# A change to a kernel

A Trainium2 kernel in raw Bass for eight cores. Each change is traced through the code before it is run; then its result is given, and at the end why.

## The inputs

From the reference program:

~~~python
D_MODEL = 1024
BATCH = 8
SEQ = 2048
DEPTH = 4
GRID_W = 64
CTX_LEN = 256
N_MIXERS = 3
Q_BLOCK = 128
ROPE_THETA = 10000.0
EPS = 1e-6
N_MOD = 6
FFN_HIDDEN = -(-(8 * D_MODEL) // (3 * 256)) * 256
CONV_WIDTH = 3
GQA_HEAD_DIM = 128
GQA_HEADS = D_MODEL // GQA_HEAD_DIM
GQA_KV_HEADS = max(GQA_HEADS // 4, 1)
GQA_GROUP = GQA_HEADS // GQA_KV_HEADS
GQA_SCALE = GQA_HEAD_DIM ** -0.5
MLA_HEADS = D_MODEL // 128
MLA_NOPE = 128
MLA_ROPE = 64
MLA_V = 128
MLA_KV_RANK = D_MODEL // 4
MLA_Q_RANK = 3 * MLA_KV_RANK
MLA_SCALE = (MLA_NOPE + MLA_ROPE) ** -0.5
N_A = (DEPTH + 2) // 3
N_B = (DEPTH + 1) // 3
N_C = DEPTH // 3
def setup_inputs(seed: int = 0) -> dict:
    key = jax.random.key(seed)
    ks = iter(jax.random.split(key, 40))
    D = D_MODEL
    f32 = jnp.float32
    def w(shape, fan_in, mult=1.0):
        return jax.random.normal(next(ks), shape, f32) * (mult * fan_in ** -0.5)
    def gain(shape):
        return 1.0 + 0.02 * jax.random.normal(next(ks), shape, f32)
    return {
        'x': jax.random.normal(next(ks), (BATCH, SEQ, D), f32),
        'c': jax.random.normal(next(ks), (BATCH, D), f32),
        'ctx': jax.random.normal(next(ks), (BATCH, CTX_LEN, D), f32),
        'c_ctx': jax.random.normal(next(ks), (D,), f32),
        'ada_w': w((DEPTH, D, N_MOD * D), D, 0.5),
        'ada_b': 0.02 * jax.random.normal(next(ks), (DEPTH, N_MOD * D), f32),
        'norm1_g': gain((DEPTH, D)),
        'norm2_g': gain((DEPTH, D)),
        'ffn_w1': w((DEPTH, D, FFN_HIDDEN), D),
        'ffn_w3': w((DEPTH, D, FFN_HIDDEN), D),
        'ffn_w2': w((DEPTH, FFN_HIDDEN, D), FFN_HIDDEN),
        'conv_w_in': w((N_A, D, 3 * D), D),
        'conv_w': w((N_A, CONV_WIDTH, D), CONV_WIDTH),
        'conv_w_out': w((N_A, D, D), D),
        'gqa_wq': w((N_B, D, GQA_HEADS * GQA_HEAD_DIM), D),
        'gqa_wk': w((N_B, D, GQA_KV_HEADS * GQA_HEAD_DIM), D),
        'gqa_wv': w((N_B, D, GQA_KV_HEADS * GQA_HEAD_DIM), D),
        'gqa_q_norm': gain((N_B, GQA_HEAD_DIM)),
        'gqa_k_norm': gain((N_B, GQA_HEAD_DIM)),
        'gqa_wo': w((N_B, GQA_HEADS * GQA_HEAD_DIM, D), GQA_HEADS * GQA_HEAD_DIM),
        'mla_w_dq': w((N_C, D, MLA_Q_RANK), D),
        'mla_q_norm': gain((N_C, MLA_Q_RANK)),
        'mla_w_uq': w((N_C, MLA_Q_RANK, MLA_HEADS * (MLA_NOPE + MLA_ROPE)), MLA_Q_RANK),
        'mla_w_dkv': w((N_C, D, MLA_KV_RANK + MLA_ROPE), D),
        'mla_kv_norm': gain((N_C, MLA_KV_RANK)),
        'mla_w_ukv': w((N_C, MLA_KV_RANK, MLA_HEADS * (MLA_NOPE + MLA_V)), MLA_KV_RANK),
        'mla_wo': w((N_C, MLA_HEADS * MLA_V, D), MLA_HEADS * MLA_V),
        'final_g': gain((D,)),
    }
~~~

## The kernel

This version passes the check below. Parts that the changes do not touch are left out, as marked.

~~~python
import contextlib
import numpy as np
import ml_dtypes
import concourse.bass as bass
import concourse.mybir as mybir
from concourse.bass_utils import run_bass_kernel_spmd
F32 = mybir.dt.float32
BF16 = mybir.dt.bfloat16
AF = mybir.ActivationFunctionType
ALU = mybir.AluOpType
D = 1024
NT = 2304
NCTX = 256
SEQ = 2048
# ... lines 15 to 17 left out
TCH = [(0, 256), (256, 512), (768, 512), (1280, 512), (1792, 512)]
# ... lines 19 to 21 left out
NW = 6
VP = 130
FGROUPS = [list(range(0, 8)), list(range(8, 15)), list(range(15, 22))]
# ... lines 25 to 30 stand in the diff
def h_base(l, s):
    return 8 if (l, s) >= (2, 1) else 0
def u_at(l, c, n):
# ... lines 34 to 51 left out
    def up(self, event):
        n = self.n
        self.n += 1
        self.where[event] = (n // self.SPAN, n % self.SPAN + 1)
        return (self.sems[n // self.SPAN] if self.sems else None, 1)
    def at(self, event):
        if not self.sems:
            return (None, 0)
        i, v = self.where[event]
        return (self.sems[i], v)
class Waiter:
# ... lines 63 to 65 left out
    def wait_ge(self, sem, value):
        if value > 0 and self.met.get(id(sem), 0) < value:
            self.e.wait_ge(sem, value)
            self.met[id(sem)] = value
class Slots:
# ... lines 71 to 74 left out
    def take(self, left_by, among=None):
        among = tuple(among) if among is not None else tuple(range(self.n))
# ... lines 77 to 79 left out
        before = self.left[i]
        self.left[i] = left_by
        return i, before
class Quiet:
    def wait_ge(self, *a, **k):
        return self
# ... lines 86 to 92 stand in the diff
        self.loads = []
        self.bank = Slots(8)
        self.tf = Slots(3)
        self.tb = Slots(4)
        self.ob = Slots(2)
        self.pp = Slots(3)
# ... lines 99 to 107 stand in the diff
        self.squared = set()
        self.sq_by = {}
# ... lines 110 to 112 left out
        self.mod_done = {l: 0 for l in range(DEPTH)}
        self.build()
    def piece(self, kind, **k):
# ... lines 116 to 126 stand in the diff
    def ps(self, left_by, among=None):
        return self.bank.take(left_by, among if among is not None else self.MAIN)
    def ps2(self, left_by, firsts):
        b, bf = self.bank.take(left_by, firsts)
# ... lines 131 to 133 left out
    def spawn(self, line, gen, delay=0):
        self.side[line].append([gen, self.clock + delay])
        return gen
    def step(self, line, early=True):
        q = self.side[line]
        while q:
            if not early and q[0][1] > self.clock:
                return False
            try:
                q[0][1] = self.clock + (next(q[0][0]) or 0)
                return True
            except StopIteration:
                q.pop(0)
        return False
    def pump(self, k=1, lines=("next", "val", "out", "mod"), early=True):
        for got in range(k):
            for i in range(len(lines)):
                self.turn += 1
                if self.step(lines[self.turn % len(lines)], early):
                    break
            else:
                return got
        return k
    def complete(self, line, gen=None):
# ... lines 158 to 175 stand in the diff
        self.piece("sq", l=l, s=s, n=n, c=c, eng=eng)
        self.sq_by[(l, s, n, c)] = (eng, "sq", l, s, n, c)
# ... lines 178 to 183 stand in the diff
                    yield
            yield
        ss = self.ps(("dve", "hm") + key + (7,), self.FILL)
        self.piece("nss", l=l, s=s, n=n, ss=ss, sq=[self.sq_by[key + (c,)] for c in range(8)])
        yield
        self.need_mod(l, 3 * s + 1)
        self.piece("nr", l=l, s=s, n=n, ss=ss)
        for c in range(0, 8, 2):
            it = self.piece("nap", l=l, s=s, n=n, c=c, ss=ss)
            it["tm"] = [self.tf.take(("act", "h") + key + (c + q,)) for q in range(2)]
# ... lines 194 to 199 stand in the diff
                self.norm_begun.add((l, s, n))
                self.spawn("out", self.gen_norm(l, s, n))
    def need_norm(self, l, s, n):
        while (l, s, n) not in self.norm_done:
            self.step("out")
# ... lines 205 to 212 left out
    def ffn(self, l, chunks, then):
        early, late = self.split(l, 1, chunks)
        if l + 1 < DEPTH:
            self.spawn("mod", self.gen_mod(l + 1))
        else:
            self.piece("diag")
        for gi, grp in enumerate(FGROUPS):
# ... lines 220 to 230 left out
            first = 2 if gi == 0 and early and late else 0
# ... lines 232 to 245 left out
            for pi, pchunks in enumerate(passes):
                for d in range(8):
                    wt = self.load_w(("ffn_w2", l, grp[0] * 128, d * 128), len(grp) * 128, 128)
                    for n in pchunks:
# ... lines 250 to 257 left out
                        if pi == 1:
                            self.pump(1 if l + 1 < DEPTH else 2, ("out",))
                    if pi == 0:
                        self.pump(1)
                while pending:
                    self.square(*pending.pop(0))
                if pi == 0 and gi == 2:
                    if l + 1 < DEPTH:
                        self.spawn_norms(l + 1, 0, [n for n in pchunks if n in then])
                    else:
                        for n in pchunks:
                            self.spawn("out", self.gen_final(n))
    def conv(self, l, chunks):
        j = l // 3
        early, late = self.split(l, 0, chunks)
        self.need_mod(l, 1)
        self.piece("cpad", l=l)
# ... lines 275 to 281 stand in the diff
            it["px"] = self.ps(("act", "xs") + key)
# ... lines 283 to 288 stand in the diff
            it["pb"] = self.ps(("dve", "z") + key)
            it["a0"] = self.tf.take(("dve", "a1") + key)
            it["a1"] = self.tf.take(("dve", "a2") + key)
            it["a2"] = self.tf.take(("dve", "z") + key)
            ws[0]["last"] = ("pe", "pb") + key
            if n % 2 == 0:
                self.pump(1)
        def begin(c, ws):
            if 0 in chunks:
                u(c, 0, ws)
                z(c, 0, ws)
# ... lines 300 to 308 left out
        first = 0
        if l == 3:
            first = 2
# ... lines 312 to 342 left out
    def attn(self, l, chunks, heads, rate):
# ... lines 344 to 351 left out
        for i in range(len(stream) + KV_LAG):
# ... lines 353 to 366 left out
            if i >= KV_LAG:
# ... lines 368 to 370 left out
                self.piece("pv", l=l, h=h, n=n, p=p, pp=done[i - KV_LAG], v=heads[h]["v"], obf=obf,
                           first=p == 0, last=p == pairs - 1)
# ... lines 373 to 386 left out
        it = self.piece("otr", l=l, h=h, n=n, o=oslot, plane=plane)
# ... lines 388 to 411 left out
    def gen_pnr(self, l, who, wt, gcol, plane, order=(1, 2, 3, 4, 0)):
# ... lines 413 to 434 left out
        for i in range(len(order) + 1):
# ... lines 436 to 442 left out
            yield 1
    def rope_piece(self, l, who, n, rows, src, plane, ready, rm):
        key = (l, who, n)
        it = self.piece("rope", l=l, who=who, n=n, rows=rows, src=src, plane=plane, ready=ready, rm=rm)
        it["b"] = self.ps(("dve", "rb") + key, self.side_banks)
        it["ta"] = self.tf.take(("dve", "rope") + key)
        it["tb"] = self.tf.take(("dve", "rope") + key)
    def gen_gv(self, l, g, wt, groups):
        for j0, nj in groups:
            for j in (j0, j0 + nj - 1):
                self.need_norm(l, 0, chunk_of(j * 128))
            it = self.piece("gv", l=l, g=g, j0=j0, nj=nj, w=wt)
            it["b"] = self.ps(("act", "gv", l, g, j0), self.side_banks)
            wt["last"] = ("pe", "gv", l, g, j0)
            yield
# ... lines 458 to 463 stand in the diff
        def make(h):
            def gen():
                wq = self.load_w(("gqa_wq", 0, 0, h * 128), D, 128)
                yield from self.gen_pnr(l, ("q", h), wq, VOFF["gqn"], QP[h % 4])
# ... lines 468 to 470 left out
        wk0, wv0, wq0, wk1, wv1 = [self.load_w(x, D, 128) for x in (
            ("gqa_wk", 0, 0, 0), ("gqa_wv", 0, 0, 0), ("gqa_wq", 0, 0, 0), ("gqa_wk", 0, 0, 128), ("gqa_wv", 0, 0, 128))]
        for order, groups in (((1, 2, 0), GVG[:3]), ((3, 4), GVG[3:])):
            for line, who, wt, g, plane in (("next", ("k", 0), wk0, "gkn", 8), ("alt", ("q", 0), wq0, "gqn", QP[0]),
                                            ("next", ("k", 1), wk1, "gkn", 9)):
                self.spawn(line, self.gen_pnr(l, who, wt, VOFF[g], plane, order))
            for g, wt in ((0, wv0), (1, wv1)):
                self.spawn("val", self.gen_gv(l, g, wt, groups))
            while self.side["next"] or self.side["alt"] or self.side["val"]:
                self.pump(1, ("next", "out", "alt", "val"))
        self.attn(l, chunks, heads, 1.0)
    def gen_mla_head(self, l, h, chunks, kv, q):
        par = h % 2
        if q:
            wt = self.load_w(("mla_w_uq", 0, 0, h * 192), 768, 128)
            for n in chunks:
                while h >= 3 and ((h - 3) // 2, n) not in self.projected:
                    self.step("out")
                it = self.piece("mk", l=l, h=h, n=n, w=wt, src=tuple(range(8, 14)), plane=self.mla_q(h), what="Q",
                                ready=("dve", "lat", l, 0, 5, n))
# ... lines 491 to 510 left out
        if kv:
            wt = self.load_w(("mla_w_ukv", 0, 0, h * 256), 256, 256)
            for n in ALL5:
                it = self.piece("mk", l=l, h=h, n=n, w=wt, src=(14, 15), plane=par, what="K",
                                ready=("dve", "lat", l, 1, 1, n))
# ... lines 516 to 525 left out
    def mla(self, l, chunks):
# ... lines 527 to 530 left out
        for which, (wname, cols, base, gcol, parts) in enumerate((
                ("mla_w_dq", 6, 8, VOFF["mqn"], ([n for n in early if n], late)), ("mla_w_dkv", 2, 14, VOFF["mkvn"], (ALL5,)))):
# ... lines 533 to 556 left out
        wt = self.load_w(("mla_w_dkv", 0, 0, 256), D, 64)
# ... lines 558 to 573 left out
        self.spawn("next", heads[0]["make"]())
        self.complete("next")
        self.attn(l, chunks, heads, 1.34)
    def gen_final(self, n):
        ss = self.ps(("act", "rstd", n), self.FILL)
        self.piece("fss", n=n, ss=ss)
        yield
        for t in range(4):
            for half in range(2):
                it = self.piece("fx", n=n, t=t, half=half)
                eng = "act" if half == 0 else "dve"
                it["b"] = self.ps((eng, "fo", n, half, t), self.FILL if n < 3 else None)
                it["o"] = self.fo.take(("out", n, half, t))
                yield
    def build(self):
        for j in range(3):
# ... lines 590 to 601 stand in the diff
            if kind == 0:
                self.conv(l, chunks)
            elif kind == 1:
# ... lines 605 to 608 left out
        for n in (3, 4):
            self.spawn("out", self.gen_final(n))
        self.complete("out")
def _rope_tables():
    rows = np.repeat(np.arange(SEQ // 64, dtype=np.float32), 64)
    cols = np.tile(np.arange(64, dtype=np.float32), SEQ // 64)
# ... lines 615 to 630 left out
def _consts():
    ident = np.eye(128, dtype=np.float32)
# ... lines 633 to 646 left out
class Program:
    def __init__(self):
# ... lines 649 to 658 left out
        self.wd = {
# ... lines 660 to 671 left out
            "mla_w_dkv": inp("mla_w_dkv", [1, D, 320]),
            "mla_w_ukv": inp("mla_w_ukv", [1, 256, 2048]),
            "mla_wo": inp("mla_wo", [1, D, D]),
        }
        self.out = nc.dram_tensor("out", [SEQ, D], F32, kind="ExternalOutput").ap()
# ... lines 677 to 679 left out
    def up(self, *event):
        return self.tally[event[0]].up(event)
    def at(self, event):
        if event is None:
            return (None, 0)
        return self.tally[event[0]].at(event)
    def pl(self, i, n):
        t0, sz = TCH[n]
# ... lines 688 to 694 stand in the diff
    def vt(self, i):
        return self.VT[:, i:i + 1]
    def sp_program(self, e):
        w = Waiter(e)
        e.dma_start(out=self.ident[:], in_=self.ident_d).then_inc(self.s_const, 16)
        e.dma_start(out=self.CB[:], in_=self.cb_d).then_inc(self.s_const, 16)
        for it in self.plan.order:
            k = it["kind"]
            if k == "vec":
                j = it["j"]
                e.dma_start(out=self.VST[:, j, :], in_=self.vecs[j * 128:(j + 1) * 128, :]).then_inc(self.s_vec[j], 16)
            elif k == "xin":
                j = it["j"]
# ... lines 708 to 716 stand in the diff
                    w.wait_ge(*self.at(("dve", "rc", 1, ("q", 7), 4)))
                for u in range(2):
# ... lines 719 to 727 left out
        for slot in sorted(self.out_n):
            w.wait_ge(self.s_out[slot], self.out_n[slot])
    def at_out(self, event):
        if event is not None and event[0] == "out":
# ... lines 732 to 736 left out
    def pool_program(self, e):
        w = Waiter(e)
        for ld in self.plan.loads:
            name, i, r0, c0 = ld["src"]
# ... lines 741 to 746 stand in the diff
        ones = self.CB[:, 0, :]
        w.wait_ge(self.s_const, 32)
        def weights(ld):
            w.wait_ge(self.s_w[ld["slot"]], ld["val"])
            return self.wv(ld)
        for it in self.plan.order:
            k = it["kind"]
            if k == "vec":
# ... lines 755 to 758 left out
                e.transpose(self.PS[b][:, 0:128], self.VST[:, j, :], self.ident[:]).then_inc(*self.up("pe", "vec", j))
            elif k == "xin":
                j = it["j"]
                w.wait_ge(self.s_x[j % 4], 16 * (j // 4 + 1))
                for half in range(2):
                    b, bf = it["b%d" % half]
# ... lines 765 to 780 stand in the diff
                b, bf = it["ss"]
                w.wait_ge(*self.at(bf))
                for c in range(8):
                    w.wait_ge(*self.at(it["sq"][c]))
                    m = e.matmul(self.PS[b][:, 0:sz], ones, self.pl(h_base(l, s) + c, n), start=c == 0, stop=c == 7)
                m.then_inc(*self.up("pe", "ss", l, s, n))
            elif k == "fss":
# ... lines 788 to 793 left out
                for t in range(4):
                    for c in range(8):
                        m = e.matmul(self.PS[b][:, t:t + 1], self.PL[:, 8 + c, t0 + t * 128:t0 + (t + 1) * 128], self.CB[:, 0, 0:1],
                                     start=t == 0 and c == 0, stop=t == 3 and c == 7, skip_group_check=True)
# ... lines 798 to 851 left out
            elif k == "proj":
# ... lines 853 to 855 left out
                w.wait_ge(*self.at(it["ready"]))
                w.wait_ge(*self.at(bf))
                np_ = len(it["planes"])
                for q, plane in enumerate(it["planes"]):
                    ld, row, col = it["ws"][q]
# ... lines 861 to 873 left out
            elif k == "pnr2":
# ... lines 875 to 879 left out
                e.matmul(self.PS[b][:, 0:sz], ones, self.TB[it["sq"][0]][:, 0:sz], start=True, stop=True).then_inc(*self.up("pe", "qss", l, who, n))
# ... lines 881 to 885 left out
            elif k == "rope":
                l, who, n, rows = it["l"], it["who"], it["n"], it["rows"]
                sz = TCH[n][1]
                b, bf = it["b"]
                w.wait_ge(*self.at(it["ready"]))
# ... lines 891 to 905 left out
            elif k == "s":
# ... lines 907 to 911 left out
                else:
                    w.wait_ge(*self.at(("act", "mk", l, h, "Q", n)))
                    w.wait_ge(*self.at(("dve", "rope", l, ("pe", h), n)))
# ... lines 915 to 918 left out
                for t in range(2):
# ... lines 920 to 923 left out
                    else:
                        w.wait_ge(*self.at(("act", "mk", l, h, "K", tn)))
                        w.wait_ge(*self.at(("dve", "rope", l, "kpe", tn) if tn else ("act", "mpe", l, "kpe", 0)))
# ... lines 927 to 930 left out
            elif k == "pv":
                l, h, n, p = it["l"], it["h"], it["n"], it["p"]
                sz = TCH[n][1]
                w.wait_ge(*self.at(("dve", "ones")))
# ... lines 935 to 957 left out
            elif k == "mk":
# ... lines 959 to 962 left out
                w.wait_ge(*self.at(it["ready"]))
# ... lines 964 to 1000 left out
            elif k == "latss":
# ... lines 1002 to 1004 left out
                if it["first"]:
                    w.wait_ge(*self.at(af))
                w.wait_ge(*self.at(("act", "latq", l, which, c, n)))
                e.matmul(self.PS[a][:, 0:sz], ones, self.TB[it["sq"]][:, 0:sz], start=it["first"], stop=it["last"]).then_inc(*self.up("pe", "latss", l, which, c, n))
    def act_program(self, e):
        w = Waiter(e)
        for it in self.plan.order:
            k = it["kind"]
            if k == "cond":
                w.wait_ge(*self.at(("dve", "vec", 0)))
                e.activation(self.condT[:, :, 0], self.VT[:, 0:8], AF.Silu).then_inc(*self.up("act", "cond0"))
                e.activation(self.condT[:, :, 1], self.VT[:, 8:16], AF.Silu).then_inc(*self.up("act", "cond"))
            elif k == "xin":
                j = it["j"]
                b = it["b1"][0]
# ... lines 1020 to 1031 stand in the diff
                    for ev in self.x_ready(l, s, n, c):
                        w.wait_ge(*self.at(ev))
                    t0, sz = TCH[n]
                    e.activation(self.pl(h_base(l, s) + c, n), self.XT[:, c, t0:t0 + sz], AF.Square).then_inc(*self.up("act", "sq", l, s, n, c))
            elif k == "nr":
# ... lines 1037 to 1041 left out
                e.activation(b, b, AF.Ln, scale=1.0 / D, bias=self.epsT[:, 0:1]).then_inc(*self.up("act", "ln", l, s, n))
                w.wait_ge(*self.at(("act", "ln", l, s, n)))
                e.activation(b, b, AF.Exp, scale=-0.5).then_inc(*self.up("act", "r", l, s, n))
            elif k == "nap":
# ... lines 1046 to 1052 stand in the diff
                    w.wait_ge(*self.at(("dve", "hm", l, s, n, c)))
                    e.activation(self.pl(h_base(l, s) + c, n), self.TF[it["tm"][q][0]][:, 0:sz], AF.Identity,
                                 scale=self.MOD[:, l, (3 * s + 1) * 8 + c, j:j + 1], bias=self.MOD[:, l, 3 * s * 8 + c, j:j + 1]).then_inc(*self.up("act", "h", l, s, n, c))
            elif k == "fss":
# ... lines 1057 to 1059 left out
                e.activation(b, b, AF.Ln, scale=1.0 / D, bias=self.epsT[:, 0:1]).then_inc(*self.up("act", "rln", n))
# ... lines 1061 to 1084 left out
            elif k == "cz":
# ... lines 1086 to 1092 left out
                e.activation(self.TF[slot][:, 0:sz], self.FP[:, o - 1:o - 1 + sz], AF.Copy,
                             scale=self.vt(VOFF["convw"] + (l // 3) * 24 + c)).then_inc(*self.up("act", "a0", l, c, n))
            elif k == "pnr1":
# ... lines 1096 to 1103 left out
                e.activation(self.TB[slot][:, 0:sz], self.PS[it["b"][0]][:, 0:sz], AF.Copy, scale=self.vt(it["gcol"])).then_inc(*self.up("act", "qg", l, who, n))
            elif k == "pnr2":
# ... lines 1106 to 1111 left out
                e.activation(rs, self.PS[it["b"][0]][:, 0:sz], AF.Ln, scale=1.0 / 128, bias=self.epsT[:, 0:1]).then_inc(*self.up("act", "qln", l, who, n))
# ... lines 1113 to 1119 left out
            elif k == "s":
# ... lines 1121 to 1126 left out
                e.activation(self.PP[slot][:, :, 0:sz], self.PSA[:, b:b + 2, 0:sz], AF.Exp, scale=it["scale"]).then_inc(*self.up("act", "p", l, h, n, p))
# ... lines 1128 to 1132 left out
            elif k == "mpe":
# ... lines 1134 to 1136 left out
                if n == 0:
                    e.activation(self.PL[0:64, 6, 0:sz], self.PS[it["b"][0]][0:64, 0:sz], AF.Copy).then_inc(*self.up("act", "mpe", l, who, n))
# ... lines 1139 to 1142 left out
            elif k == "lat":
# ... lines 1144 to 1150 left out
                e.activation(self.pl(it["plane"], n), self.PS[b][:, 0:sz], AF.Copy, scale=self.vt(it["gcol"])).then_inc(*self.up("act", "latc", l, which, c, n))
# ... lines 1152 to 1156 left out
    def act_rstd(self, e, w, b, summed, lnt, out, outf, nfeat, sz, evln, evr):
        slot, sf = lnt
# ... lines 1159 to 1161 left out
        e.activation(self.TF[slot][:, 0:sz], self.PS[b][:, 0:sz], AF.Ln, scale=1.0 / nfeat, bias=self.epsT[:, 0:1]).then_inc(*self.up(*evln))
# ... lines 1163 to 1167 left out
    def x_ready(self, l, s, n, c):
        if s == 0 and l == 0:
            j = (TCH[n][0] + TCH[n][1]) // 128 - 1
            return [("dve", "xin", j), ("act", "xin", j)]
        if s == 0:
            return [("dve", "f2", l - 1, 2, c, n)]
        return [("dve", "po", l, {0: 0, 1: 3, 2: 3}[l % 3], c, n)]
# ... lines 1175 to 1181 stand in the diff
                j = it["j"]
                w.wait_ge(*self.at(("pe", "vec", j)))
                e.tensor_copy(self.VT[:, j * 128:min(338, (j + 1) * 128)], self.PS[it["b"][0]][:, 0:min(128, 338 - j * 128)]).then_inc(*self.up("dve", "vec", j))
            elif k == "xin":
                j = it["j"]
# ... lines 1187 to 1202 stand in the diff
                    for ev in self.x_ready(l, s, n, c):
                        w.wait_ge(*self.at(ev))
# ... lines 1205 to 1216 left out
            elif k == "diag":
# ... lines 1218 to 1220 left out
                for c in range(8):
                    m = e.tensor_scalar(self.FP[:, c * 128:(c + 1) * 128], self.ident[:], self.vt(VOFF["fing"] + c), None, ALU.mult)
# ... lines 1223 to 1236 left out
                e.tensor_tensor(self.pl(8 - h_base(l, 1) + it["fi"], n), self.TF[it["s1"][0]][:, 0:sz], self.PS[it["p3"][0]][:, 0:sz], ALU.mult).then_inc(*self.up("dve", "g", l, f, n))
            elif k == "f2":
# ... lines 1239 to 1245 stand in the diff
                e.scalar_tensor_tensor(xa, self.PS[it["b"][0]][:, 0:sz], self.mod_gate(l, 1, d, n), xa, ALU.mult, ALU.add).then_inc(*self.up("dve", "f2", l, gi, d, n))
            elif k == "proj":
# ... lines 1248 to 1263 stand in the diff
            elif k == "cu":
                l, c, n = it["l"], it["c"], it["n"]
# ... lines 1266 to 1270 left out
                if p >= 0:
                    last = 0 if n == 0 else min(n + 1, 4)
                    w.wait_ge(*self.at(("act", "a0", l, p, last)))
                    w.wait_ge(*self.at(("dve", "z", l, p, last)))
                e.tensor_tensor(self.FP[:, o:o + sz], self.PS[it["pc"][0]][:, 0:sz], self.TF[it["xs"][0]][:, 0:sz], ALU.mult).then_inc(*self.up("dve", "u", l, c, n))
            elif k == "cz":
# ... lines 1277 to 1279 left out
                wc = VOFF["convw"] + (l // 3) * 24 + c
# ... lines 1281 to 1284 left out
                e.scalar_tensor_tensor(self.TF[a1][:, 0:sz], self.FP[:, o:o + sz], self.vt(wc + 8), self.TF[a0][:, 0:sz],
                                       ALU.mult, ALU.add).then_inc(*self.up("dve", "a1", l, c, n))
                w.wait_ge(*self.at(it["a2"][1]))
                w.wait_ge(*self.at(("dve", "a1", l, c, n)))
                e.scalar_tensor_tensor(self.TF[a2][:, 0:sz], self.FP[:, o + 1:o + 1 + sz], self.vt(wc + 16), self.TF[a1][:, 0:sz],
                                       ALU.mult, ALU.add).then_inc(*self.up("dve", "a2", l, c, n))
# ... lines 1291 to 1293 left out
            elif k == "pnr2":
# ... lines 1295 to 1311 left out
                e.tensor_tensor(self.QA[ta][:, 0:sz], self.QA[ta][:, 0:sz], self.TF[tb][:, 0:sz], ALU.add).then_inc(*self.up("dve", "rc", l, who, n))
            elif k == "pnr3":
# ... lines 1314 to 1316 left out
                w.wait_ge(*self.at(("dve", "rc" if n else "ra", l, who, n)))
                e.tensor_tensor(self.pl(it["plane"], n), self.QA[it["ta"]][:, 0:sz], self.RS[it["rs"]][:, 0:sz], ALU.mult).then_inc(*self.up("dve", "qn", l, who, n))
            elif k == "rope":
                l, who, n, rows = it["l"], it["who"], it["n"], it["rows"]
# ... lines 1321 to 1325 left out
                w.wait_ge(*self.at(it["ready"]))
                w.wait_ge(*self.at(taf))
                e.tensor_tensor(self.TF[ta][0:rows, 0:sz], self.TB[it["src"]][0:rows, 0:sz], self.TAB[0:rows, 0, c0:c0 + sz], ALU.mult).then_inc(*self.up("dve", "ra", l, who, n))
                w.wait_ge(*self.at(tbf))
                w.wait_ge(*self.at(("pe", "rot", l, who, n)))
                e.tensor_tensor(self.TF[tb][0:rows, 0:sz], self.PS[it["b"][0]][0:rows, 0:sz], self.TAB[0:rows, 1, c0:c0 + sz], ALU.mult).then_inc(*self.up("dve", "rb", l, who, n))
                w.wait_ge(*self.at(("dve", "rb", l, who, n)))
                e.tensor_tensor(self.PL[0:rows, it["plane"], t0:t0 + sz], self.TF[ta][0:rows, 0:sz], self.TF[tb][0:rows, 0:sz], ALU.add).then_inc(*self.up("dve", "rope", l, who, n))
            elif k == "ofin":
# ... lines 1335 to 1337 left out
                rc = self.RCP[:, slot, 0:nq, :]
                w.wait_ge(*self.at(("pe", "pv", l, h, n, 8 if n else 0)))
                e.reciprocal(rc, self.OPS[:, 0:nq, 128:129]).then_inc(*self.up("dve", "rc", l, h, n))
                w.wait_ge(*self.at(sf))
                w.wait_ge(*self.at(("dve", "rc", l, h, n)))
                e.tensor_tensor(self.OB[slot][:, 0:nq, :], self.OPS[:, 0:nq, 0:128], rc.to_broadcast([128, nq, 128]), ALU.mult).then_inc(*self.up("dve", "on", l, h, n))
# ... lines 1344 to 1348 left out
            elif k == "mv":
                l, h, j0, nj = it["l"], it["h"], it["j0"], it["nj"]
                w.wait_ge(*self.at(("pe", "mv", l, h, j0)))
                e.tensor_copy(self.VX[:, it["v"], j0:j0 + nj, 0:128], self.PS[it["b"][0]][:, 0:nj * 128].rearrange("p (t d) -> p t d", d=128)).then_inc(*self.up("dve", "mv", l, h, j0))
            elif k == "latr":
# ... lines 1354 to 1356 left out
                for c in range(it["cols"]):
                    pa = self.pl(it["base"] + c, n)
                    e.tensor_tensor(pa, pa, self.RS[it["rs"][0]][:, 0:sz], ALU.mult).then_inc(*self.up("dve", "lat", l, which, c, n))
            elif k == "zero":
                l, plane = it["l"], it["plane"]
                w.wait_ge(*self.at(("pe", "rot", l, "kpe", 4)))
                e.memset(self.PL[64:128, plane, :], 0.0).then_inc(*self.up("dve", "zero", l, plane))
    def build(self):
        nc = self.nc
        with contextlib.ExitStack() as st:
            def sb(name, shape, dtype):
                return st.enter_context(nc.sbuf_tensor(name, shape, dtype))
            def sem(name):
                return st.enter_context(nc.semaphore(name))
            self.XT = sb("XT", [128, 8, NT], F32)
            self.PL = sb("PL", [128, NPL, NT], BF16)
# ... lines 1373 to 1387 stand in the diff
            self.VST = self.RS[0][:, 0:384].rearrange("p (s t) -> p s t", t=128)
            self.ident = sb("ident_sb", [128, 128], F32)
            self.CB = sb("CB", [128, 4, 128], BF16)
            self.VT = sb("VT", [128, 338], F32)
            self.condT = sb("condT", [128, 8, 2], BF16)
            self.MOD = sb("MOD", [128, DEPTH, 48, 2], F32)
            self.epsT = sb("epsT", [128, 1], F32)
# ... lines 1395 to 1397 left out
            self.OPS = PSA[:, 4:6, :].rearrange("p b (q t) -> p (b q) t", t=256)
            self.s_const = sem("const_in")
# ... lines 1400 to 1406 stand in the diff
                self.prev_o, self.out_n, self.out_at = {}, {}, {}
                run(Quiet())
            out_at = self.count_stores()
            for t in self.tally.values():
                t.sems = [sem("%s_done%d" % (t.name, i)) for i in range(t.n // t.SPAN + 1)]
# ... lines 1412 to 1420 left out
        n, at = {}, {}
        for it in self.plan.order:
# ... lines 1423 to 1428 left out
def _host_consts():
    if "c" not in _CACHE:
        ident, cb = _consts()
        _CACHE["c"] = (ident, cb, _rope_tables())
    return _CACHE["c"]
def make_in_maps(inputs, cores):
    ident, cb, rope = _host_consts()
# ... lines 1436 to 1476 left out
~~~

## The check

Each version is built for the chip and then run in the instruction-level simulator with its race detector on. The run must end, and the outputs must be finite and agree with the reference within bounds. A version can fail by a data race, a semaphore race, a deadlock, NaN or inf, wrong values, a read of memory that it has not written, or a refusal by the build. The simulator fills memory that was never written with NaN and refuses most reads of bytes that still belong to an earlier tile. The race detector takes semaphore waits and drains, with what follows from them, as order. Queue order serves between TensorE's matmuls and transposes, except in the row-tile case below; on another engine it does not order a compute instruction's write after an earlier compute instruction's read, whatever the distance. It also counts as data races, when nothing orders them, two engines on one PSUM bank and 32-partition quadrant, reads included; two matmuls from different row tiles of one tiling mode into one bank and quadrant; and two Pool instructions in which different Q7 cores both read or both write the same 16 partitions, the cores being counted from each operand's start partition. A wait on an engine's compute instruction covers its earlier compute instructions. Most reads of SBUF or PSUM bytes last written under another tensor's name are refused, padding included.

## Change 1, to the kernel above

~~~diff
--- before.py
+++ after.py
@@ -25,6 +25,9 @@
 GVG = [(0, 4), (4, 4), (8, 2), (10, 4), (14, 4)]
 DVE_SQ = (1, 3, 6)
 KV_LAG = 2
+RINGS = {"w": (0, NW), "m": (NW, 3), "p": (NW + 3, 16)}
+NBUF = NW + 19
+MROW = 2312
 VOFF = {"c": 0, "cctx": 8, "adab": 16, "n1g": 208, "n2g": 240, "convw": 272, "fing": 320,
         "gqn": 328, "gkn": 329, "mqn": 330, "mkvn": 336}
 VROWS = 384
@@ -86,7 +89,8 @@
     then_inc = matmul = transpose = activation = tensor_tensor = tensor_scalar = wait_ge
     scalar_tensor_tensor = tensor_copy = reciprocal = memset = dma_start = wait_ge
 class Plan:
-    MAIN = (0, 1, 2, 3, 4, 5)
+    MAIN = (0, 1, 2, 3, 4)
+    MODB = (5,)
     FILL = (6, 7)
     def __init__(self):
         self.order = []
@@ -99,9 +103,11 @@
         self.rs = Slots(2)
         self.qa = Slots(4)
         self.fo = Slots(6)
-        self.w_last = [None] * NW
-        self.w_count = [0] * NW
-        self.side = {"next": [], "alt": [], "val": [], "out": [], "mod": []}
+        self.w_last = [None] * NBUF
+        self.w_count = [0] * NBUF
+        self.w_turn = {"w": 0, "m": 0, "p": 0}
+        self.x_tiles = 0
+        self.side = {"x": [], "next": [], "alt": [], "val": [], "out": [], "mod": []}
         self.turn = 0
         self.clock = 0
         self.side_banks = self.MAIN
@@ -116,11 +122,13 @@
         k["kind"] = kind
         self.order.append(k)
         return k
-    def load_w(self, src, rows, cols):
-        slot = len(self.loads) % NW
+    def load_w(self, src, rows, cols, ring="w", ready=None):
+        first, size = RINGS[ring]
+        slot = first + self.w_turn[ring] % size
+        self.w_turn[ring] += 1
         self.w_count[slot] += 16
         w = {"src": src, "rows": rows, "cols": cols, "slot": slot, "val": self.w_count[slot],
-             "before": self.w_last[slot], "last": None}
+             "before": self.w_last[slot], "ready": ready, "last": None}
         self.w_last[slot] = w
         self.loads.append(w)
         return w
@@ -158,18 +166,22 @@
         while self.side[line] and (gen is None or gen in [x[0] for x in self.side[line]]):
             self.step(line)
     def gen_mod(self, l):
-        for fc in range(48):
-            wt = self.load_w(("ada_w", l, 0, fc * 128), D, 128)
-            ev = ("act", "mod", l, fc)
-            b, bf = self.ps(ev)
-            wt["last"] = ("pe", "mod", l, fc)
-            self.piece("mod", l=l, fc=fc, w=wt, b=b, bf=bf)
-            if fc in (15, 39):
-                self.piece("modp", l=l, sub=0 if fc == 15 else 1)
-            self.mod_done[l] = fc + 1
-            yield
+        ready = {0: ("pe", "xin", 14), 1: None, 2: ("dve", "rc", 1, ("q", 7), 4), 3: ("dve", "rope", 2, ("pe", 7), 4)}[l]
+        for v in range(6):
+            b = None
+            for q in range(8):
+                wt = self.load_w(("ada_w", l, q * 128, v * 1024), 128, 1024, *(("p",) if l == 0 and v < 2 else ("m", ready)))
+                if q == 0:
+                    b = self.ps(("dve", "mod", l, v), self.MODB)
+                wt["last"] = ("pe", "mod", l, v, q)
+                self.piece("mod", l=l, v=v, q=q, w=wt, b=b[0], bf=b[1])
+                if q == 7:
+                    self.mod_done[l] = v + 1
+                    if v in (1, 4):
+                        self.piece("modp", l=l, sub=v // 4)
+                yield
     def need_mod(self, l, v):
-        while self.mod_done[l] < (v + 1) * 8:
+        while self.mod_done[l] < v + 1:
             self.step("mod")
     def square(self, l, s, n, c, eng):
         self.squared.add((l, s, n))
@@ -178,6 +190,8 @@
     def gen_norm(self, l, s, n):
         key = (l, s, n)
         if key not in self.squared:
+            if l == 0:
+                self.need_x(n)
             for c in range(8):
                 self.square(l, s, n, c, "dve" if c in DVE_SQ else "act")
                 if c == 3:
@@ -194,6 +208,16 @@
             if c == 6:
                 self.norm_done.add(key)
             yield
+    def gen_x(self):
+        for j in range(18):
+            it = self.piece("xin", j=j)
+            it["b0"] = self.ps(("dve", "xin", j))
+            it["b1"] = self.ps(("act", "xin", j))
+            self.x_tiles = j + 1
+            yield
+    def need_x(self, n):
+        while self.x_tiles * 128 < TCH[n][0] + TCH[n][1]:
+            self.step("x")
     def spawn_norms(self, l, s, chunks):
         for n in chunks:
             if (l, s, n) not in self.norm_begun:
@@ -275,7 +299,7 @@
         def cw(c):
             return [self.load_w(("conv_w_in", j, 0, o + c * 128), D, 128) for o in (0, D, 2 * D)]
         def u(c, n, ws):
-            self.need_norm(l, 0, min(n + 1, 4) if l == 0 and c == 0 else n)
+            self.need_norm(l, 0, n)
             key = (l, c, n)
             it = self.piece("cu", l=l, c=c, n=n, wc=ws[1], wx=ws[2])
             it["pc"] = self.ps(("dve", "u") + key)
@@ -283,6 +307,8 @@
             it["xs"] = self.tf.take(("dve", "u") + key)
             ws[1]["last"] = ("pe", "pc") + key
             ws[2]["last"] = ("pe", "px") + key
+            if l == 0 and c == 0:
+                self.pump(6, ("x", "out"))
         def z(c, n, ws):
             key = (l, c, n)
             it = self.piece("cz", l=l, c=c, n=n, wb=ws[0])
@@ -458,6 +484,7 @@
     def gqa(self, l, chunks):
         early, late = self.split(l, 0, chunks)
         self.piece("tables", l=l, which=0)
+        self.piece("ones")
         QP = (10, 11, 12, 13)
         self.pair_w = {}
         self.projected = set()
@@ -590,12 +617,14 @@
             it = self.piece("vec", j=j)
             it["b"] = self.ps(("dve", "vec", j))
         self.piece("cond")
-        for j in range(18):
-            it = self.piece("xin", j=j)
-            it["b0"] = self.ps(("dve", "xin", j))
-            it["b1"] = self.ps(("act", "xin", j))
         lat = [1, 2, 3, 4]
+        self.spawn("x", self.gen_x())
         self.spawn("mod", self.gen_mod(0))
+        for j in range(4):
+            self.step("x")
+        for c in range(8):
+            self.square(0, 0, 0, c, "dve" if c in DVE_SQ else "act")
+        self.need_mod(0, 1)
         for l in range(DEPTH):
             kind = l % 3
             chunks = ALL5 if l < 2 else lat
@@ -688,7 +717,7 @@
         return self.PL[:, i, t0:t0 + sz]
     def wv(self, w):
         kc = w["rows"] // 128
-        return self.WR[w["slot"]][:, 0:kc * w["cols"]].rearrange("p (c n) -> p c n", n=w["cols"])
+        return self.WBUF[w["slot"]][:, 0:kc * w["cols"]].rearrange("p (c n) -> p c n", n=w["cols"])
     def mod_gate(self, l, s, d, n):
         j = 1 if n == 0 else 0
         return self.MOD[:, l, (3 * s + 2) * 8 + d, j:j + 1]
@@ -708,9 +737,10 @@
                 src = self.ctx[j * 128:(j + 1) * 128, :] if j < 2 else self.x[(j - 2) * 128:(j - 1) * 128, :]
                 if j >= 4:
                     w.wait_ge(*self.at(("pe", "xin", j - 4)))
-                e.dma_start(out=self.XST[:, j % 4, :], in_=src).then_inc(self.s_x[j % 4], 16)
+                e.dma_start(out=self.XST[j % 4], in_=src).then_inc(self.s_x[j % 4], 16)
             elif k == "tables":
                 l, base = it["l"], 2 * it["which"]
+                w.wait_ge(*self.at(("pe", "mod", l, 5, 7)))
                 w.wait_ge(*self.at(("dve", "z", 0, 7, 4)))
                 w.wait_ge(*self.at(("act", "a0", 0, 7, 4)))
                 if it["which"] == 1:
@@ -741,6 +771,8 @@
             src = self.wd[name][i][r0:r0 + ld["rows"], c0:c0 + ld["cols"]].rearrange("(c p) n -> p c n", p=128)
             if ld["before"] is not None:
                 w.wait_ge(*self.at(ld["before"]["last"]))
+            if ld["ready"] is not None:
+                w.wait_ge(*self.at(ld["ready"]))
             e.dma_start(out=self.wv(ld), in_=src).then_inc(self.s_w[ld["slot"]], 16)
     def pe_program(self, e):
         w = Waiter(e)
@@ -765,16 +797,17 @@
                     w.wait_ge(*self.at(bf))
                     for q in range(4):
                         c = half * 4 + q
-                        m = e.transpose(self.PS[b][:, q * 128:(q + 1) * 128], self.XST[:, j % 4, c * 128:(c + 1) * 128], self.ident[:])
+                        m = e.transpose(self.PS[b][:, q * 128:(q + 1) * 128], self.XST[j % 4][:, c * 128:(c + 1) * 128], self.ident[:])
                     m.then_inc(*(self.up("pe", "xin0", j) if half == 0 else self.up("pe", "xin", j)))
             elif k == "mod":
-                l, fc = it["l"], it["fc"]
+                l, v, q = it["l"], it["v"], it["q"]
                 wt = weights(it["w"])
                 w.wait_ge(*self.at(("act", "cond")))
                 w.wait_ge(*self.at(it["bf"]))
-                for q in range(8):
-                    m = e.matmul(self.PS[it["b"]][:, 0:2], wt[:, q, :], self.condT[:, q, :], start=q == 0, stop=q == 7)
-                m.then_inc(*self.up("pe", "mod", l, fc))
+                for f in range(8):
+                    m = e.matmul(self.PS[it["b"]][:, f * 2:f * 2 + 2], wt[:, 0, f * 128:(f + 1) * 128], self.condT[:, q, :],
+                                 start=q == 0 and f == 0, stop=q == 7 and f == 7, skip_group_check=True)
+                m.then_inc(*self.up("pe", "mod", l, v, q))
             elif k == "nss":
                 l, s, n = it["l"], it["s"], it["n"]
                 sz = TCH[n][1]
@@ -1020,12 +1053,6 @@
                 w.wait_ge(*self.at(("pe", "xin", j)))
                 e.activation(self.XT[:, 4:8, j * 128:(j + 1) * 128], self.PS[b][:, :].rearrange("p (c t) -> p c t", t=128),
                              AF.Copy).then_inc(*self.up("act", "xin", j))
-            elif k == "mod":
-                l, fc = it["l"], it["fc"]
-                w.wait_ge(*self.at(("dve", "vec", 2)))
-                w.wait_ge(*self.at(("pe", "mod", l, fc)))
-                o = VOFF["adab"] + l * 48 + fc
-                e.activation(self.MOD[:, l, fc, :], self.PS[it["b"]][:, 0:2], AF.Identity, bias=self.vt(o)).then_inc(*self.up("act", "mod", l, fc))
             elif k == "sq":
                 l, s, n, c = it["l"], it["s"], it["n"], it["c"]
                 if it["eng"] == "act":
@@ -1046,7 +1073,7 @@
                 l, s, n = it["l"], it["s"], it["n"]
                 sz = TCH[n][1]
                 j = 1 if n == 0 else 0
-                w.wait_ge(*self.at(("act", "mod", l, (3 * s) * 8 + 7)))
+                w.wait_ge(*self.at(("dve", "mod", l, 3 * s)))
                 w.wait_ge(*self.at(("dve", "mp", l, s)))
                 for q in range(2):
                     c = it["c"] + q
@@ -1175,7 +1202,6 @@
     def dve_program(self, e):
         w = Waiter(e)
         e.memset(self.epsT[:], EPS).then_inc(*self.up("dve", "eps"))
-        e.memset(self.VX[:, :, :, 128:129], 1.0).then_inc(*self.up("dve", "ones"))
         for it in self.plan.order:
             k = it["kind"]
             if k == "vec":
@@ -1187,16 +1213,27 @@
                 w.wait_ge(*self.at(("pe", "xin0", j)))
                 e.tensor_copy(self.XT[:, 0:4, j * 128:(j + 1) * 128],
                               self.PS[it["b0"][0]][:, :].rearrange("p (c t) -> p c t", t=128)).then_inc(*self.up("dve", "xin", j))
+            elif k == "mod":
+                l, v, q = it["l"], it["v"], it["q"]
+                if q == 7:
+                    o = VOFF["adab"] + l * 48 + v * 8
+                    w.wait_ge(*self.at(("dve", "vec", 2)))
+                    w.wait_ge(*self.at(("pe", "mod", l, v, 7)))
+                    e.tensor_tensor(self.MOD[:, l, v * 8:v * 8 + 8, :], self.PS[it["b"]][:, 0:16].rearrange("p (c j) -> p c j", j=2),
+                                    self.VT[:, o:o + 8].rearrange("p (c j) -> p c j", j=1).to_broadcast([128, 8, 2]),
+                                    ALU.add).then_inc(*self.up("dve", "mod", l, v))
             elif k == "modp":
                 l, sub = it["l"], it["sub"]
                 v = 1 if sub == 0 else 4
-                w.wait_ge(*self.at(("act", "mod", l, v * 8 + 7)))
-                w.wait_ge(*self.at(("dve", "vec", 2)))
+                w.wait_ge(*self.at(("dve", "mod", l, v)))
                 og = VOFF["n1g" if sub == 0 else "n2g"] + l * 8
                 for j in range(2):
                     m = e.scalar_tensor_tensor(self.MOD[:, l, v * 8:v * 8 + 8, j], self.MOD[:, l, v * 8:v * 8 + 8, j], 1.0, self.VT[:, og:og + 8],
                                                ALU.add, ALU.mult)
                     m.then_inc(*self.up("dve", "mp%d" % j if j == 0 else "mp", l, sub))
+            elif k == "ones":
+                w.wait_ge(*self.at(("pe", "xin", 17)))
+                e.memset(self.VX[:, :, :, 128:129], 1.0).then_inc(*self.up("dve", "ones"))
             elif k == "sq":
                 l, s, n, c = it["l"], it["s"], it["n"], it["c"]
                 if it["eng"] == "dve":
@@ -1239,7 +1276,7 @@
                 l, gi, d, n = it["l"], it["gi"], it["d"], it["n"]
                 t0, sz = TCH[n]
                 w.wait_ge(*self.at(("pe", "f2", l, gi, d, n)))
-                w.wait_ge(*self.at(("act", "mod", l, 40 + d)))
+                w.wait_ge(*self.at(("dve", "mod", l, 5)))
                 if gi > 0:
                     w.wait_ge(*self.at(("dve", "f2", l, gi - 1, d, n)))
                 xa = self.XT[:, d, t0:t0 + sz]
@@ -1248,16 +1285,15 @@
                 l, part, d, n = it["l"], it["part"], it["d"], it["n"]
                 t0, sz = TCH[n]
                 w.wait_ge(*self.at(("pe", "po", l, part, d, n)))
-                w.wait_ge(*self.at(("act", "mod", l, 16 + d)))
+                w.wait_ge(*self.at(("dve", "mod", l, 2)))
                 if part > 0:
                     w.wait_ge(*self.at(("dve", "po", l, part - 1, d, n)))
                 xa = self.XT[:, d, t0:t0 + sz]
                 e.scalar_tensor_tensor(xa, self.PS[it["b"][0]][:, 0:sz], self.mod_gate(l, 0, d, n), xa, ALU.mult, ALU.add).then_inc(*self.up("dve", "po", l, part, d, n))
             elif k == "cpad":
                 l = it["l"]
-                if l == 0:
-                    w.wait_ge(*self.at(("pe", "xin", 17)))
-                else:
+                if l == 3:
+                    w.wait_ge(*self.at(("pe", "mod", 3, 5, 7)))
                     w.wait_ge(*self.at(("dve", "rope", 2, ("pe", 7), 4)))
                 for i, col in enumerate((0, 257, 258, 2307) if l == 0 else (0, 2049, 2052, 4101)):
                     e.memset(self.FP[:, col:col + 1], 0.0).then_inc(*self.up("dve", "pad%d" % i if i < 3 else "pad", l))
@@ -1373,15 +1409,19 @@
             FPT = sb("FP", [128, UW], F32)
             self.FP = FPT[:, :]
             self.TAB = FPT[:, 0:2 * SEQ].rearrange("p (u t) -> p u t", t=SEQ)
-            self.XST = FPT[:, 0:2 * SEQ].rearrange("p (s t) -> p s t", t=1024)
             self.FO = FPT[:, 1024:4096].rearrange("p (s t) -> p s t", t=512)
             self.QA = [self.PL[:, 14 + i // 2, i % 2 * 1024:i % 2 * 1024 + 1024].bitcast(F32) for i in range(4)]
-            self.VX = sb("VX", [128, 2, 18, VP], BF16)
-            self.WR = [sb("WR%d" % i, [128, 1024], BF16) for i in range(NW)]
+            VXT = sb("VX", [128, 2 * 18 * VP], BF16)
+            self.VX = VXT[:, :].rearrange("p (v t d) -> p v t d", v=2, d=VP)
+            self.WBUF = [sb("WR%d" % i, [128, 1024], BF16) for i in range(NW)]
+            self.WBUF += [FPT[:, MROW + i * 512:MROW + (i + 1) * 512].bitcast(BF16) for i in range(3)]
+            self.WBUF += [self.PL[:, 8 + i // 2, i % 2 * 1024:i % 2 * 1024 + 1024] for i in range(16)]
             self.TF = [sb("TF%d" % i, [128, 512], F32) for i in range(3)]
             self.TB = [sb("TB%d" % i, [128, 512], BF16) for i in range(4)]
             self.OB = [sb("OB%d" % i, [128, 4, 128], BF16) for i in range(2)]
-            self.PP = [sb("PP%d" % i, [128, 2, 512], BF16) for i in range(3)]
+            PPT = sb("PP", [128, 3 * 1024], BF16)
+            self.PP = [PPT[:, i * 1024:(i + 1) * 1024].rearrange("p (t q) -> p t q", t=2) for i in range(3)]
+            self.XST = [VXT[:, 0:2048].bitcast(F32), VXT[:, 2048:4096].bitcast(F32), FPT[:, MROW:MROW + 1024], PPT[:, 0:2048].bitcast(F32)]
             self.RS = [sb("RS%d" % i, [128, 512], F32) for i in range(2)]
             self.RCP = sb("RCP", [128, 2, 4, 1], F32)
             self.RST = sb("RST", [128, 4, 4], F32)
@@ -1400,7 +1440,7 @@
             self.s_vec = [sem("vec_in%d" % j) for j in range(3)]
             self.s_x = [sem("x_in%d" % j) for j in range(4)]
             self.s_rope = sem("rope_in")
-            self.s_w = [sem("w_in%d" % j) for j in range(NW)]
+            self.s_w = [sem("w_in%d" % j) for j in range(NBUF)]
             self.s_out = [sem("out_done%d" % j) for j in range(6)]
             programs = (self.pe_program, self.act_program, self.dve_program, self.sp_program, self.pool_program)
             for run in programs:
~~~

### Trace

1. Hunks in diff order.
 - Constants: `RINGS` splits buffers into w (slots 0-5), m (6-8) and p (9-24); `NBUF` is 25 and `MROW` is 2312.
 - `MAIN` drops bank 5, and `MODB` is (5,).
 - `load_w` gains a ring and a `ready` event; side line "x" is added.
 - `gen_mod` emits 6×8 pieces on row blocks, with `ready` per layer; `need_mod` counts v.
 - `gen_norm` calls `need_x` at layer 0; `gen_x` emits the 18 `xin` pieces lazily.
 - `u` drops the look-ahead norm and pumps 6 steps of ("x","out") at l=0, c=0.
 - `gqa` emits "ones". The prologue steps x four times, squares chunk 0 and needs mod v=1.
 - `wv` uses `WBUF`. SP uses the new `XST`, and `tables` waits for the layer's last mod matmul.
 - Pool waits on `ready`. The PE mod matmuls are reshaped to 16 columns.
 - The ACT mod write moves to DVE, and its waiters follow. The VX ones memset moves, and the `cpad` waits change.
 - Buffers m lie in FP, p in PL planes 8-15, and the four XST slots in VX, FP and PP.

2. Buffer geometry. m buffers are `FPT[:, MROW + i * 512:...]`: f32 columns 2312-2824, 2824-3336 and 3336-3848. XST[2] is 2312-3336, so it shares bytes with m0 and m1. Layer 0 pads reach column 2307, below 2312. XST[2] is filled for j=2, 6, 10 and 14, so `ready` for layer 0, `("pe", "xin", 14)`, protects its last reader. p buffers end at column 2048 of a 2304-column plane, and each view is 1024 bf16. `wv` gives kc=1, a [128,1,1024] view, matching `wt[:, 0, f * 128:...]`. The sizes agree.

3. PSUM accumulation. Eight column pairs share one bank, with `start=q == 0 and f == 0`. Does the single start spoil the others? It clears the bits of the whole bank. At q=0 each f=1..7 finds its columns clear and overwrites, and at q=1..7 all add. The Trainium skill's PSUM page allows exactly this: first_mm only on the first matmul issued there, with disjoint columns. DVE then reads columns 0:16 after `("pe","mod",l,v,7)`, with one PSUM input, and writes MOD in fp32. This closes.

4. The p ring: layer 0, v=0 and v=1 make 16 loads for 16 slots, with no reuse and no ready wait. Conv's z consumers come after `need_mod(0, 1)` in the plan, and a wait on a later PE event covers those mod matmuls. The lines naming z's destination plane are left out.

5. The m ring and queue order. Pool walks `self.plan.loads` in order and blocks on `w.wait_ge(*self.at(ld["ready"]))`. PE walks `self.plan.order` in order, and a mod piece begins with `weights(it["w"])`, which waits for that load's `s_w`. Question: can the plan place the layer 0, v=2, q=0 piece before `xin` 14 in PE order? If so, PE would wait for a load that waits for a later PE instruction. The plan must be run by hand.

6. Prologue. `self.turn` is 0. `for j in range(4): self.step("x")` emits xin 0-3 and sets x_tiles to 4. `need_mod(0, 1)` steps "mod" until `mod_done` is 2, emitting exactly 16 `mod` pieces and stopping at the yield after v=1, q=7. `step` does not touch `turn`. The generator's next step is v=2, q=0.

7. `conv(0)`: `split` has unprinted lines, but norms must be spawned there, since `need_norm` spins on "out". `begin(0, ws)` runs `u(0,0)`. `need_norm(0,0,0)` steps "out" until chunk 0's c=6, and chunk 0 needs no more tiles (its squares are already emitted). Then `self.pump(6, ("x", "out"))` runs:
 - turn 1, index 1, "out": generator 0 ends and is popped; norm 1 starts, and `need_x(1)` requires 768/128=6 tiles, so xin 4 and 5 are emitted, followed by squares.
 - turn 2, "x": xin 6.
 - turn 3, "out": the remaining squares.
 - turn 4, "x": xin 7.
 - turn 5, "out": nss.
 - turn 6, "x": xin 8.
 
 State: x_tiles=9, turn=6.

8. Next is `z(0,0)`, which ends with `if n % 2 == 0: self.pump(1)`. Default lines are ("next","val","out","mod"). Turn becomes 7, and 7 % 4 = 3 selects "mod". That step runs v=2, q=0: `load_w(..., "m", ready)` returns slot 6, and a `mod` piece enters the plan. xin 9 to xin 17 are not yet in the plan.

9. Does spawn order change this? If "out" held no other norm, each of the six pump steps would fall through to "x", giving x_tiles=10 and turn=12. The following pump would then try "val", "out" and "mod" at turns 13-15, and mod would still be chosen before xin 14. Only a spawn order putting chunk 4 ahead of chunk 0 would force all 18 tiles early. The prologue squares chunk 0 first and the printed `u` goes with chunk 0 first, so that is unlikely. The deciding `split` lines and any pump ahead of `begin(0)` are left out.

10. Runtime result. Pool reaches the slot 6 load and waits for `("pe","xin",14)`. PE reaches mod(0,2,0) and waits on `s_w[6]` ≥ 16. The xin 14 transposes stand behind it in the PE stream. The Trainium skill's tensor engine page says MATMULs start and complete in program order and only LDWEIGHTS is pulled ahead, so the transposes cannot overtake. `Waiter` drops a wait only for a value already waited for; this is the first wait on slot 6, `val` 16. Neither engine can advance, and the other engines starve behind PE.

11. Remaining places. `tables` waits for `("pe","mod",l,5,7)`, which protects m buffers from TAB writes. Layer 2 loads wait for the layer 1 `rc` event, and layer 3 loads for the layer 2 rope. "ones" waits for `xin` 17, the last of the XST readers in VX. XST[3] occupies 2048 of PP's 3072 columns and is read before any attention write. XST slot reuse keeps its wait on `xin` j-4. No earlier race appears.

12. Weighing. The geometry, accumulation and later-layer guards hold on the printed lines. The cycle of steps 8 and 10 depends on plan order rather than timing, so it would occur on every schedule. The uncertainty is the unprinted `split` and the lines around `begin`. The forecast is a hang early in layer 0, between PE and Pool.

Verdict before the run: it deadlocks (chance of passing: 13 in 100).

### Result

The version deadlocked.

~~~text
DeadlockException: Deadlock detected!
simulate(): machine quiescent with 5 timeline(s) still parked — deadlock:
  Core 0: PE waits for PL, PL waits for PE.
  Core 0: PE is stuck at I-347 (EventSemaphore, just before kernel.py:808): w_in6 (Sem115) is 0 and must be >= 16. PL I-37905 (DMACopy, kernel.py:776) would add 16, but comes 1 instruction after I-37904, where PL is stuck; 58 more instructions would add to it.
  Core 0: PL is stuck at I-37904 (EventSemaphore, just before kernel.py:776): pe_done0 (Sem140) is 42 and must be >= 60. PE I-355 (Matmult, kernel.py:808) would add 1, but comes 8 instructions after I-347, where PE is stuck; 2957 more instructions would add to it.
  Core 0: ACT is stuck at I-26923 (EventSemaphore, just before kernel.py:1111): pe_done0 (Sem140) is 42 and must be >= 45. PE I-355 (Matmult, kernel.py:808) would add 1, but comes 8 instructions after I-347, where PE is stuck; 2957 more instructions would add to it.
  Core 0: SP is stuck at I-38955 (EventSemaphore, just before kernel.py:740): pe_done0 (Sem140) is 42 and must be >= 47. PE I-355 (Matmult, kernel.py:808) would add 1, but comes 8 instructions after I-347, where PE is stuck; 2957 more instructions would add to it.
  Core 0: DVE is stuck at I-32299 (EventSemaphore, just before kernel.py:1311): act_done0 (Sem142) is 43 and must be >= 44. ACT I-26924 (Activation, kernel.py:1111) would add 1, but comes 1 instruction after I-26923, where ACT is stuck; 2185 more instructions would add to it.
~~~

## Trying a fix

Steps 8 and 10 found it: PE parks at w_in6 = 0, needing 16, and Pool at pe_done0 = 42, needing 60. `ready` requires xin 14 earlier in the plan. The layer-start waits on mod (5,7) in `tables` and `cpad` need the same guarantee.

~~~diff
--- before.py
+++ after.py
@@ -171,4 +171,6 @@
             b = None
             for q in range(8):
+                while l == 0 and v > 1 and self.x_tiles < 15:
+                    self.step("x")
                 wt = self.load_w(("ada_w", l, q * 128, v * 1024), 128, 1024, *(("p",) if l == 0 and v < 2 else ("m", ready)))
                 if q == 0:
@@ -629,4 +631,6 @@
             kind = l % 3
             chunks = ALL5 if l < 2 else lat
+            if l > 0:
+                self.need_mod(l, 5)
             if kind == 0:
                 self.conv(l, chunks)
~~~

Every PE instruction up to xin 14 now uses only loads that precede the first m load, so Pool's wait can be met. The other edit puts all mod pieces of layers 1 to 3 before `tables` and `cpad`, and outside attention, whose `OPS` view includes bank 5. No buffer or space total changes. The main risk is a second fault that the early hang hid, likely in bank 5 or in the buffers laid over FP, VX and PP. Chance of passing: 70 in 100.

The patched version passed the check.

The pass confirms the first hunk: it places xin 14 before any m load and cures the fault. It gives up spreading xin 9 to 14 over later pumps. That the layer-start waits "need the same guarantee" is a precaution: no run shows their mod pieces late, and neither hunk was tested alone. Where `tables` stands in `mla` is left out. The patched version was not run on a chip.

## Why change 1 failed

The rule, from the code and the message, is that a load must not wait for a PE instruction that stands at or behind a PE instruction needing that load or a later one in Pool's queue, since Pool issues its loads in order. Before the change, `build` placed all 18 xin pieces ahead of `conv`, and no load had a `ready` wait. The cycle is in the emitted waits, so a chip would hang too: the Trainium skill's page on hangs names unsatisfiable semaphore waits as a cause (not run).

The trace in hindsight. The verdict was right. Step 8 decided it, with step 10 closing the cycle. Step 7's count of nine tiles is confirmed: 3 vec, 18 xin (two increments for each of nine tiles), 16 mod, 2 norm sums and `pc`, `px` and `pb` add up to the PE count in the message.
Step 9 is false: "Only a spawn order putting chunk 4 ahead of chunk 0 would force all 18 tiles early". Chunk 4 directly after chunk 0 would also do it, at turn 1. For xin 14 alone, chunk 3 there would suffice: 14 tiles at turn 1, then xin 14 at turn 2.
Step 10 is false in "drops a wait only for a value already waited for": lower values and 0 are dropped too. Its conclusion for slot 6 holds.
Steps 7 to 9 rested on the left-out `split` and spawn lines; the result settles that doubt. The patched version's pass is consistent with steps 2 and 3, on the m buffers' bytes and the shared bank.

To carry over. When a change makes a load wait for a PE event and also emits PE pieces lazily, run the plan's turn counter by hand and check that the awaited PE instruction is placed before the first piece that consumes the load or any load queued after it.
